# A change to a kernel

A Trainium2 kernel in raw Bass. Each change is traced through the code before it is run; then its result is given, and at the end why.

## The inputs

From the reference program:

~~~python
D_MODEL = 1024
BATCH = 1
SEQ = 256
DEPTH = 1
CHUNK = 64
RNN_WIDTH = 1024
RNN_BLOCKS = 16
RNN_BLOCK_DIM = RNN_WIDTH // RNN_BLOCKS
CONV_WIDTH = 4
LRU_C = 8.0
FOX_HEADS = 16
FOX_HEAD_DIM = 64
FOX_WIDTH = FOX_HEADS * FOX_HEAD_DIM
QUERY_BLOCK = 128
N_BRANCHES = 2
IN_COLS = 2 * RNN_WIDTH + 3 * FOX_WIDTH + FOX_HEADS + N_BRANCHES * D_MODEL
N_EXPERTS = 32
TOP_K = 4
D_FF = 1024
SWIGLU_LIMIT = 7.0
SWIGLU_ALPHA = 1.702
RMS_EPS = 1e-6
kernel_name = "hybrid_rglru_fox_moe_block"
_drawn_inputs = setup_inputs
def setup_inputs(seed: int = 0) -> dict:
    key = jax.random.key(seed)
    ks = jax.random.split(key, 24)
    f32 = jnp.float32
    nrm = lambda k, shape, scale: jax.random.normal(k, shape, f32) * scale
    u = jax.random.uniform(ks[9], (RNN_WIDTH,), f32, 0.9, 0.999)
    sig_l = u ** (1.0 / LRU_C)
    lru_lambda = jnp.log(sig_l) - jnp.log1p(-sig_l)
    return {
        "x": nrm(ks[0], (BATCH, SEQ, D_MODEL), 1.0),
        "g_mix": 1.0 + nrm(ks[1], (D_MODEL,), 0.02),
        "w_in": nrm(ks[2], (D_MODEL, IN_COLS), D_MODEL ** -0.5),
        "conv_w": nrm(ks[3], (CONV_WIDTH, RNN_WIDTH), CONV_WIDTH ** -0.5),
        "conv_b": nrm(ks[4], (RNN_WIDTH,), 0.01),
        "w_rg": nrm(ks[5], (RNN_BLOCKS, RNN_BLOCK_DIM, RNN_BLOCK_DIM), RNN_BLOCK_DIM ** -0.5),
        "b_rg": nrm(ks[6], (RNN_WIDTH,), 0.01),
        "w_ig": nrm(ks[7], (RNN_BLOCKS, RNN_BLOCK_DIM, RNN_BLOCK_DIM), RNN_BLOCK_DIM ** -0.5),
        "b_ig": nrm(ks[8], (RNN_WIDTH,), 0.01),
        "lru_lambda": lru_lambda,
        "b_f": 2.0 + nrm(ks[10], (FOX_HEADS,), 0.1),
        "w_lru_out": nrm(ks[11], (RNN_WIDTH, D_MODEL), RNN_WIDTH ** -0.5),
        "w_fox_out": nrm(ks[12], (FOX_WIDTH, D_MODEL), FOX_WIDTH ** -0.5),
        "w_o": nrm(ks[13], (D_MODEL, D_MODEL), D_MODEL ** -0.5),
        "g_ffn": 1.0 + nrm(ks[14], (D_MODEL,), 0.02),
        "w_router": nrm(ks[15], (D_MODEL, N_EXPERTS), D_MODEL ** -0.5),
        "b_router": nrm(ks[16], (N_EXPERTS,), 0.01),
        "w_gate_up": nrm(ks[17], (N_EXPERTS, D_MODEL, 2 * D_FF), D_MODEL ** -0.5),
        "b_gate_up": nrm(ks[18], (N_EXPERTS, 2 * D_FF), 0.01),
        "w_down": nrm(ks[19], (N_EXPERTS, D_FF, D_MODEL), D_FF ** -0.5),
        "b_down": nrm(ks[20], (N_EXPERTS, D_MODEL), 0.01),
        "g_final": 1.0 + nrm(ks[21], (D_MODEL,), 0.02),
    }
def setup_inputs(seed=0):
    import zlib
    import numpy as np
    out = dict(_drawn_inputs(seed))
    spreads = {}
    factors = {'b_rg': 26.616, 'b_ig': 25.74, 'b_gate_up': 8.0, 'b_down': 8.0, 'g_final': 20.972}
    for name, (base, spread) in spreads.items():
        noise = np.random.default_rng([zlib.crc32(name.encode()), seed]).standard_normal(out[name].shape)
        drawn = base * np.exp(spread * noise) if base else spread * noise
        out[name] = __import__('jax').numpy.asarray(drawn.astype(out[name].dtype))
    for name, factor in factors.items():
        out[name] = (out[name] * factor).astype(out[name].dtype)
    return out
~~~

## The kernel

This version passes the check below. Parts that the changes do not touch are left out, as marked.

~~~python
import math
from contextlib import ExitStack
import numpy as np
import concourse.bass as bass
from concourse import mybir
F32 = mybir.dt.float32
F32R = mybir.dt.float32r
I32 = mybir.dt.int32
ALU = mybir.AluOpType
ACT = mybir.ActivationFunctionType
AX = mybir.AxisListType
P = 128
S, D = 256, 1024
TT = S // P
KT = D // P
HEADS, HD = 16, 64
N_EXP, TOP_K, FF = 32, 4, 1024
# ... lines 18 to 24 left out
CHUNK = 2048
MIX_RING = 5
SLOTS = 64
ROUNDS = S // SLOTS
PAIRS = N_EXP // 2
GU_CHUNKS, DN_CHUNKS = KT, KT // 2
EXP_CHUNKS = GU_CHUNKS + DN_CHUNKS
ALL_CHUNKS = N_EXP * EXP_CHUNKS
C_LRU, C_K, C_Q, C_V, C_LG, C_GL, C_GF, C_WL, C_WF, C_WO = (4 * i for i in range(10))
# ... lines 34 to 42 left out
N_PLACES = 23
PAIR_AT = [1, 3, 5, 7, 9, 19, 21, 11, 13, 15, 17]
SINGLES = 12
QUAD_AT = [7, 19, 11, 15, 1]
FIRST = [0] + [p + i for p in PAIR_AT for i in range(2)]
# ... lines 48 to 64 left out
AFTER, COUNT, LOAD_OF, PLACE_OF, TOTAL = [], [], {}, {}, [0] * N_PLACES
_last = {}
for _i, (_h, _n, _p) in enumerate(LOADS):
    AFTER.append(max((_last.get(_p + _m, -1) for _m in range(_n))))
    TOTAL[_p] += 2 if _i in BY_HALVES or _i in FIRST_AGAIN else 1
    COUNT.append(TOTAL[_p])
    for _m in range(_n):
# ... lines 72 to 77 stand in the diff
                 w_lru_out, w_fox_out, w_o, g_ffn, w_router, b_router, w_gate_up, b_gate_up,
                 w_down, b_down, g_final, out):
    ctx = ExitStack()
    with ctx:
# ... lines 82 to 85 left out
        def sem(name):
            return ctx.enter_context(nc.semaphore(name))
        def alias(name, shape, dt, at):
            return nc.alloc_sbuf_tensor_at(name, shape, dt, offset=at)
        BUF = 4 * CHUNK
        PADDED = 4 * KT * (S + CONV - 1)
# ... lines 92 to 103 left out
        place_at = [take(PADDED if n == "lp" else BUF) for n in in_order]
        at = dict(zip(in_order, place_at))
# ... lines 106 to 118 left out
        R = alias("R", [P, KT, S], F32, r_at)
        I = alias("I", [P, KT, S], F32, i_at)
# ... lines 121 to 126 left out
        gl_at = take()
        GL = alias("GL", [P, KT, S], F32, gl_at)
        GF = alias("GF", [P, KT, S], F32, lp_at)
        probs_at = room("probs", 2 * 4 * 2 * 3 * P)
# ... lines 131 to 137 left out
        rest_row = sb("rest_row", [P, 1])
        same_half = sb("same_half", [P, P])
        rows = sb("rows", [NVEC, P])
# ... lines 141 to 159 left out
        mult = flat(lru_pad)[:, 0:2048].rearrange("p (j s) -> p j s", j=KT)
# ... lines 161 to 164 left out
        x2 = alias("x2", [P, TT, D], F32, hh_at)
        def as_read(t):
            return t.rearrange("q t (m i n) -> q t m i n", m=2, i=4)
        assert [place_at[p] for p in FIRST] == [at[n] for n in (
            "spare", "spare2", "spare3", "spare4", "spare5", "spare6", "spare7", "lg", "k", "v", "q", "mix0", "hl", "mix1", "lp",
            "xc", "mix2", "mix3", "whi0", "r", "i", "whi1", "mix4")]
        slot = [alias(f"slot{i}", [P, CHUNK], F32, p) for i, p in enumerate(place_at)]
        pairs = {i: alias(f"pair{i}", [P, 2 * CHUNK], F32, place_at[i]) for i in sorted({p for _, n, p in LOADS if n == 2})}
        quads = {i: alias(f"quad{i}", [P, 4 * CHUNK], F32, place_at[i]) for i in QUAD_AT}
        spill = 7
        yo = slot[5].rearrange("p (t d) -> p t d", t=TT)
        h2T_tail = alias("h2T_tail", [P, 2, S], F32, bias_at + 4 * 2 * P)
        def strips(c):
# ... lines 178 to 189 stand in the diff
        sig = flat(x_sb)[:, 512:1024]
        up = flat(x_sb)[:, 1024:1536]
        actT = gate.rearrange("p (j h s) -> p j h s", h=2, s=SLOTS)
        actT_late = alias("actT_late", [P, 512], F32, bias_at)[:, :].rearrange("p (j h s) -> p j h s", h=2, s=SLOTS)
        Y = flat(x_sb)[:, 1536:2048]
        actT_first = Y.rearrange("p (j h s) -> p j h s", h=2, s=SLOTS)
        Y_last = flat(GL)[:, 0:512]
        hg = flat(GL)[:, 0:1024].rearrange("p (k i s) -> p k i s", k=KT, i=2)
        selWT = flat(GL)[:, 1024:1536].rearrange("p (i n) -> p i n", i=2)
        sel = flat(GL)[:, 1536:1792].rearrange("p (t i s) -> p t i s", t=TT, i=2)
        selW = alias("selW", [P, TT, 2, P], F32, bias_at)
        onehot = alias("onehot", [P, 2, P], F32R, wr_at)
        EW = N_EXP + TOP_K
        lg, rep, top8, msk, expw = (sb(n, [P, TT, w]) for n, w in (("lg", EW), ("rep", EW), ("top8", 8), ("msk", N_EXP), ("expw", N_EXP)))
        tri, ones = (alias(n, [P, P], F32, at)[:, :] for n, at in (("tri", bias_at), ("ones", bias_at + 4 * P)))
# ... lines 205 to 210 left out
        pj = [bank("pj0"), bank("pj1")]
# ... lines 212 to 221 left out
        mix_loaded = [sem(f"mix{i}_loaded") for i in range(MIX_RING)]
        loaded = [sem(f"slot{i}_loaded") for i in range(N_PLACES)]
        x_loaded = [sem(f"x{t}_loaded") for t in range(TT)]
        rows_loaded, gatew_loaded, small_loaded, late_loaded, gfin_loaded = (
            sem(n) for n in ("rows_loaded", "gatew_loaded", "small_loaded", "late_loaded", "gfin_loaded"))
        ident_ready, pick_ready, preset, prefix_ready = (
            sem(n) for n in ("ident_ready", "pick_ready", "preset", "prefix_ready"))
        decay_stored, bias_masked = sem("decay_stored"), sem("bias_masked")
        bias_loaded = [sem(f"bias{i}_loaded") for i in range(2)]
        gp_step, act_step, dve_step = sem("gp_step"), sem("act_step"), sem("dve_step")
        chunk_done = sem("chunk_done")
        hi_ready, lo_front_ready, lo_back_ready = sem("hi_ready"), sem("lo_front_ready"), sem("lo_back_ready")
        act_evac, dve_evac = sem("act_evac"), sem("dve_evac")
        hT32_ready, hT_hi_ready, hT_lo_ready = sem("hT32_ready"), sem("hT_hi_ready"), sem("hT_lo_ready")
        y_hi_ready, y_lo_ready, o_hi_ready, o_lo_ready, m_hi_ready, m_lo_ready = (
            sem(n) for n in ("y_hi_ready", "y_lo_ready", "o_hi_ready", "o_lo_ready", "m_hi_ready", "m_lo_ready"))
        gmix_loaded, sumsq_ready, rms_ready, xs_ready, vec_psum, vec_ready, hT_psum, wr_ready = (
            sem(n) for n in ("gmix_loaded", "sumsq_ready", "rms_ready", "xs_ready", "vec_psum", "vec_ready", "hT_psum",
                             "wr_ready"))
        tap_ready = sem("tap_ready")
        half_chunk, x2_last = sem("half_chunk"), sem("x2_last")
        conv_even, conv_ready, gates_psum, ri_ready, loga_ready, tanh_ready, a_ready, mult2_ready, mult_ready = (
            sem(n) for n in ("conv_even", "conv_ready", "gates_psum", "ri_ready", "loga_ready", "tanh_ready", "a_ready",
                             "mult2_ready", "mult_ready"))
        lam_abs, lam_exp, gelu_ready, gl_ready, gf_ready, ylru_ready, scans_done, merged_ready = (
            sem(n) for n in ("lam_abs", "lam_exp", "gelu_ready", "gl_ready", "gf_ready", "ylru_ready", "scans_done", "merged_ready"))
# ... lines 248 to 255 stand in the diff
        sel_first, gathered_early, first_by_act, first_by_dve = sem("sel_first"), sem("gathered_early"), sem("first_by_act"), sem("first_by_dve")
        sel_ready, selw_ready, onehot_ready, gathered, hga_ready, hgb_ready, gate_ready, up_ready, sig_ready, glu_ready, act_ready = (
            sem(n) for n in ("sel_ready", "selw_ready", "onehot_ready", "gathered", "hga_ready", "hgb_ready", "gate_ready",
                             "up_ready", "sig_ready", "glu_ready", "act_ready"))
        selw_transposed, selwt_ready, act_transposed, actT_ready, y_ready, scattered = (
# ... lines 261 to 267 stand in the diff
        bank_done, norm_part = sem("bank_done"), sem("norm_part")
        block = ctx.enter_context(nc.Block())
        def mixer_chunk_src(c):
            g = c // 4 * 4
            if g == C_V:
                pair, half = divmod(c - g, 2)
                col = W_IN_COL[g] + pair * 2 * CC
                return w_in[half * D // 2:(half + 1) * D // 2, col:col + 2 * CC].rearrange("(k p) n -> p k n", p=P)
# ... lines 276 to 281 left out
        def _(sp):
            for t in range(TT):
                sp.dma_start(x_sb[:, t, :], x[0, t * P:(t + 1) * P, :]).then_inc(x_loaded[t], 16)
            def load_src(e, c, n):
# ... lines 286 to 294 stand in the diff
            free_after[lg_at] = lambda: sp.wait_ge(ylru_ready, 1)
            free_after[k_at] = lambda: sp.wait_ge(s_psum, HEADS)
# ... lines 297 to 300 left out
            free_after[xc_at] = lambda: (sp.wait_ge(m_hi_ready, 5), sp.wait_ge(m_lo_ready, 5))
            free_after[whi_at[0]] = lambda: sp.wait_ge(chunk_done, MIX_CHUNKS - 1)
# ... lines 303 to 318 stand in the diff
                sp.dma_start(bias[head % 2][:, :], decay_rows[head:head + 1, :].broadcast_to([P, 3 * P])).then_inc(bias_loaded[head % 2], 16)
            for c in range(MIX_CHUNKS):
# ... lines 321 to 333 left out
                if c == C_V + 3:
# ... lines 335 to 337 left out
                    sp.wait_ge(decay_stored, 32)
                    load_bias(0)
# ... lines 340 to 345 stand in the diff
                        for h in range(2):
# ... lines 347 to 357 stand in the diff
                if part == 0:
                    sp.wait_ge(half_chunk, 3)
                else:
                    sp.wait_ge(chunk_done, MIX_CHUNKS)
                for load in BY_HALVES:
                    h, _, p = LOADS[load]
                    cols = slice(part * CHUNK // 2, (part + 1) * CHUNK // 2)
                    sp.dma_start(slot[p][:, cols], load_src(*ORDER[h], 1)[:, cols]).then_inc(loaded[p], 16)
            for load in FIRST_AGAIN:
                h, _, p = LOADS[load]
                sp.wait_ge(gates_read, AFTER[load] + 1)
                sp.dma_start(slot[p][:, 0:CHUNK // 2], load_src(*ORDER[h], 1)[:, 0:CHUNK // 2]).then_inc(loaded[p], 16)
                sp.wait_ge(chunk_done, MIX_CHUNKS + AFTER[load] + 1)
                sp.dma_start(slot[p][:, CHUNK // 2:], load_src(*ORDER[h], 1)[:, CHUNK // 2:]).then_inc(loaded[p], 16)
            for load in range(FIRST_AGAIN[-1] + 1, len(LOADS) - 1):
                load_expert(load)
            h, _, p = LOADS[-1]
            sp.wait_ge(chunk_done, MIX_CHUNKS + AFTER[-1] + 1)
            for part, landed in enumerate((loaded[p], end_loaded)):
                cols = slice(part * CHUNK // 2, (part + 1) * CHUNK // 2)
                sp.dma_start(slot[p][:, cols], load_src(*ORDER[h], 1)[:, cols]).then_inc(landed, 16)
            sp.wait_ge(chunk_done, MIX_CHUNKS + N_PLACES + 1)
            sp.dma_start(gfin_b, g_final.rearrange("(a n) -> a n", a=1).broadcast_to([P, D])).then_inc(gfin_loaded, 16)
            sp.wait_ge(flag_ready, 1)
            over = sp.value_load(flag_i[0:1, 0:1], min_val=0, max_val=1)
            with sp.If(over > 0):
                sp.wait_ge(chunk_done, MIX_CHUNKS + ALL_CHUNKS)
                with sp.Fori(1, ROUNDS) as r:
                    with sp.Fori(0, N_EXP) as e:
                        for c in range(EXP_CHUNKS):
                            sp.wait_ge(chunk_done, r * ALL_CHUNKS + e * EXP_CHUNKS + (MIX_CHUNKS + c - EXP_CHUNKS + 1))
                            sp.dma_start(slot[spill + c][:, :], load_src(e, c, 1)).then_inc(loaded[spill + c], 16)
# ... lines 390 to 396 left out
        def _(g):
            steps = [0]
            def link(ins):
                steps[0] += 1
                ins.then_inc(gp_step, 1)
                g.wait_ge(gp_step, steps[0])
# ... lines 403 to 414 left out
            for h in (0, SLOTS):
                g.memset(same_half[h:h + SLOTS, h:h + SLOTS], 1.0).then_inc(pick_ready, 1)
                g.wait_ge(pick_ready, 2 + h // SLOTS)
            g.iota(iota[:, :, :], pattern=[[0, 2], [1, SLOTS]], base=1, channel_multiplier=0,
                   allow_small_or_imprecise_dtypes=True).then_inc(pick_ready, 1)
# ... lines 420 to 425 stand in the diff
                g.affine_select(out=ends, in_=ends, compare_op=ALU.is_ge, fill=MASKED, base=0, pattern=[[0, 2], [-1, P]],
                                channel_multiplier=1).then_inc(bias_masked, 1)
            g.wait_ge(o_hi_ready, 1)
            g.tensor_tensor(hT_lo[:, 0:6, :], Q[:, 0:6, :], hT_hi[:, 0:6, :].bitcast(F32), ALU.subtract).then_inc(o_lo_ready, 1)
            g.wait_ge(logits_ready, HEADS)
            g.wait_ge(s_psum, HEADS)
            g.memset(ones, 1.0).then_inc(prefix_ready, 1)
# ... lines 433 to 442 stand in the diff
            def link(ins):
                steps[0] += 1
                ins.then_inc(act_step, 1)
                act.wait_ge(act_step, steps[0])
            act.dma_start(rows[V_GMIX:V_GMIX + KT, :], g_mix.rearrange("(j p) -> j p", p=P)).then_inc(gmix_loaded, 16)
            for src, r0 in ((conv_b, V_CONVB), (b_rg, V_BRG), (b_ig, V_BIG), (lru_lambda, V_LAM)):
                act.dma_start(rows[r0:r0 + KT, :], src.rearrange("(j p) -> j p", p=P)).then_inc(rows_loaded, 16)
            act.dma_start(g2[:, :], g_ffn.rearrange("(m n) -> m n", m=2)).then_inc(rows_loaded, 16)
            act.dma_start(rows[8:40, :], conv_w.rearrange("w (j p) -> (w j) p", p=P)).then_inc(rows_loaded, 16)
# ... lines 452 to 456 left out
            act.activation(stat[:, 2:3], stat[:, 0:1], ACT.Sqrt, scale=1.0 / D, bias=epsc[:, 0:1]).then_inc(rms_ready, 1)
# ... lines 458 to 461 left out
            act.activation(stat[:, 3:4], stat[:, 1:2], ACT.Sqrt, scale=1.0 / D, bias=stat[:, 7:8]).then_inc(rms_ready, 1)
            def evac(c):
# ... lines 464 to 466 left out
                if g == C_V:
                    if j % 2:
                        for t in range(TT):
                            act.activation(V[:, t, (j - 1) * CC:(j + 1) * CC], v_banks[j // 2][t][:, :], ACT.Identity).then_inc(act_evac, 1)
# ... lines 471 to 475 left out
                act.activation(dst, src, ACT.Identity).then_inc(act_evac, 1)
            def split(c):
# ... lines 478 to 480 left out
                act.activation(w_hi[c % 2][:, :, :], mix[c % MIX_RING].rearrange("p (k n) -> p k n", k=KT),
                               ACT.Identity).then_inc(hi_ready, 1)
# ... lines 483 to 494 left out
            for b in range(4):
                act.wait_ge(hT_psum, b + 1)
                for j in (2 * b, 2 * b + 1):
                    ins = act.activation(hT_hi[:, j, :], xT_bank[b][:, j % 2 * S:(j % 2 + 1) * S], ACT.Identity,
                                         scale=vec[:, V_GMIX + j:V_GMIX + j + 1])
# ... lines 500 to 504 left out
            act.activation(lru_pad[:, 1, CONV - 1:], gb[:, 0:S], ACT.Identity).then_inc(act_evac, 1)
            act.wait_ge(hT_lo_ready, 4)
            for j in range(KT):
                act.activation(hT32[:, j, :], xT_bank[j // 2][:, j % 2 * S:(j % 2 + 1) * S], ACT.Identity,
                               scale=vec[:, V_GMIX + j:V_GMIX + j + 1]).then_inc(hT32_ready, 1)
# ... lines 510 to 515 left out
            act.activation(f_parts, pt[:, 0:S], ACT.Identity).then_inc(f_parts_ready, 1)
# ... lines 517 to 533 left out
            for s in range(HEADS + 2):
# ... lines 535 to 538 left out
                if s == 1:
                    act.activation(a_sq, R[:, :, :], ACT.Exp, scale=2.0).then_inc(tanh_ready, 1)
# ... lines 541 to 549 left out
                if s % 2 == 0 and s >= 4:
                    j = s // 2 - 2
                    act.wait_ge(o_psum, 2 * j + 2)
                    act.activation(Q[:, j, :], ob[j % 2][:, 0:S], ACT.Identity).then_inc(o_evac, 1)
                if s == 3:
                    act.wait_ge(mult2_ready, 1)
                    act.activation(mult, mult, ACT.Sqrt, scale=-1.0).then_inc(mult_ready, 1)
# ... lines 557 to 559 left out
                if s == 10:
                    act.wait_ge(ylru_ready, 1)
                    act.wait_ge(scans_done, 1)
                    act.activation(y_hi[:, :, :], XC[:, :, :], ACT.Identity).then_inc(y_hi_ready, 1)
# ... lines 564 to 566 left out
                if s == 16:
# ... lines 568 to 570 left out
                    act.activation(hT_hi[:, 0:6, :], Q[:, 0:6, :], ACT.Identity).then_inc(o_hi_ready, 1)
            act.wait_ge(o_psum, HEADS)
            act.activation(Q[:, KT - 1, :], ob[1][:, 0:S], ACT.Identity).then_inc(o_evac, 1)
            act.wait_ge(o_evac, KT)
            act.activation(hT_hi[:, 6:8, :], Q[:, 6:8, :], ACT.Identity).then_inc(o_hi_ready, 1)
# ... lines 576 to 578 left out
            for j in range(3):
# ... lines 580 to 582 left out
                act.activation(y_hi[:, 2 * j:2 * j + 2, :], mg[:, 2 * j:2 * j + 2, :], ACT.Identity).then_inc(m_hi_ready, 1)
            for j in (KT - 2, KT - 1):
                act.wait_ge(merged_ready, j - 2)
                act.activation(y_hi[:, j, :], mg[:, j, :], ACT.Identity).then_inc(m_hi_ready, 1)
            after_chunk(C_WF + 3)
            for c in range(4):
# ... lines 589 to 592 left out
                for t in range(TT):
                    if c == 3:
                        act.wait_ge(x2_last, t + 1)
                    if c:
                        act.wait_ge(sumsq2, TT * (c - 1) + t + 1)
                    act.activation(sq[t].rearrange("p (i n) -> p i n", i=4), strips(c)[:, t, :, :], ACT.Square,
                                   accum_out=stat[:, 48 + 4 * t + c:49 + 4 * t + c]).then_inc(sumsq2, 1)
                    if c == 3:
                        act.wait_ge(h2T_psum, 3 + 2 * t)
                        act.activation(x_sb[:, :, 2 * CC + t * P:2 * CC + (t + 1) * P],
                                       acc[1][0][:, :].rearrange("p (a b) -> p a b", a=2)[:, :, t * P:(t + 1) * P],
                                       ACT.Identity).then_inc(h2T_ready, 1)
                        act.wait_ge(sumsq2_ready, t + 1)
                        act.activation(stat[:, 22 + t:23 + t], stat[:, 20 + t:21 + t], ACT.Sqrt, scale=1.0 / D,
                                       bias=epsc[:, 0:1]).then_inc(rms2, 1)
                if c == 2:
                    for half in range(2):
# ... lines 610 to 619 stand in the diff
            for i in range(2):
                ins = act.activation(onehot[:, i, :], same_half[:, :], ACT.Identity, scale=pick[:, i:i + 1])
            ins.then_inc(onehot_ready, 1)
            act.wait_ge(table_sets, 1)
            act.activation(nothing, epsc[:, 0:1], ACT.Exp).then_inc(table_sets, 1)
            for t in range(TT):
                act.wait_ge(neg_top, t + 1)
                act.activation(expw[:, t, :], lg[:, t, TOP_K:], ACT.Exp, bias=stat[:, 30 + t:31 + t]).then_inc(exp_top, 1)
            act.wait_ge(vec_ready, 2)
            def hg_copy(p):
                act.wait_ge(gathered, p * 2 + 1)
                for k in range(KT // 2):
                    ins = act.activation(hg[:, k, :, :], ga[:, k * P:(k + 1) * P].rearrange("p (i s) -> p i s", i=2), ACT.Identity,
                                         scale=gain[:, k // 4, k % 4:k % 4 + 1])
                ins.then_inc(hga_ready, 1)
            def sigmoid_of(n):
                act.wait_ge(gate_ready, n + 1)
                act.activation(sig, gate, ACT.Sigmoid, scale=ALPHA).then_inc(sig_ready, 1)
            def actT_copy(n, to=actT, src=pj[0]):
                act.wait_ge(act_transposed, n + 1)
                act.activation(to, src[:, :].rearrange("p (j h s) -> p j h s", h=2, s=SLOTS), ACT.Identity).then_inc(actT_ready, 1)
            def selWT_copy(p, src=pj[1]):
                act.wait_ge(selw_transposed, p + 1)
                act.activation(selWT, src[:, :].rearrange("p (i n) -> p i n", i=2), ACT.Identity).then_inc(selwt_ready, 1)
            def Y_copy(n, chunks=None):
                act.wait_ge(chunk_done, n * EXP_CHUNKS + (MIX_CHUNKS + EXP_CHUNKS) if chunks is None else chunks)
                act.activation(Y, gb[:, :], ACT.Identity).then_inc(y_ready, 1)
            def first_copy(j, ready):
                for k in (2 * j, 2 * j + 1):
# ... lines 649 to 655 stand in the diff
            first_copy(2, first_by_act)
            act.wait_ge(table_sets, 2)
            act.activation(nothing, epsc[:, 0:1], ACT.Sigmoid).then_inc(table_sets, 1)
# ... lines 659 to 663 left out
            Y_copy(0, MIX_CHUNKS + 2 * GU_CHUNKS + DN_CHUNKS)
# ... lines 665 to 683 left out
            act.activation(Y, gb[:, :], ACT.Identity).then_inc(y_ready, 1)
# ... lines 685 to 708 left out
            act.activation(stat[:, 64:65], stat[:, 63:64], ACT.Sqrt, scale=1.0 / D, bias=stat[:, 72:73]).then_inc(rms3, 1)
# ... lines 710 to 715 left out
            act.activation(stat[:, 65:66], stat[:, 75:76], ACT.Sqrt, scale=1.0 / D, bias=stat[:, 73:74]).then_inc(rms3, 1)
# ... lines 717 to 720 left out
        def _(dve):
            v = nc.vector
            steps = [0]
            def link(ins):
                steps[0] += 1
                ins.then_inc(dve_step, 1)
                dve.wait_ge(dve_step, steps[0])
            v.memset(epsc[:, :], RMS_EPS).then_inc(preset, 1)
            v.memset(wf[:, :, HEADS:], 0.0).then_inc(preset, 1)
            for i in range(4):
                v.memset(rest_row[i * N_EXP:(i + 1) * N_EXP, :], float(i % 2)).then_inc(rest_row_ready, 1)
            dve.wait_ge(rest_row_ready, 4)
# ... lines 733 to 962 left out
            def mask(t):
                link(v.match_replace(rep[:, t, :], top8[:, t, :], lg[:, t, :], -BIG))
                v.tensor_tensor(msk[:, t, :], rep[:, t, TOP_K:], lg[:, t, TOP_K:], ALU.not_equal).then_inc(mask_ready, 1)
            def negate_top(t):
                v.tensor_scalar(stat[:, 30 + t:31 + t], top8[:, t, TOP_K:TOP_K + 1], -1.0, None, ALU.mult).then_inc(neg_top, 1)
            def positions(t):
                dve.wait_ge(mask_ready, t + 1)
                dve.wait_ge(pos_psum, t + 1)
# ... lines 971 to 982 left out
            def combine_weights():
                dve.wait_ge(exp_top, TT)
# ... lines 985 to 1010 left out
            def build_sel_at(p, marks):
                v.tensor_tensor(sel, iota[:, :, :].unsqueeze(1).broadcast_to([P, TT, 2, SLOTS]),
                                pos[:, :, bass.ds(p * 2, 2)].unsqueeze(3).broadcast_to([P, TT, 2, SLOTS]),
                                ALU.is_equal).then_inc(marked, 1)
                dve.wait_ge(marked, marks + 1)
                v.tensor_tensor(sel.rearrange("p t i s -> p t (i s)"), sel.rearrange("p t i s -> p t (i s)"),
                                stat[:, 26:28].unsqueeze(2).broadcast_to([P, TT, P]), ALU.mult).then_inc(sel_ready, 1)
            def weigh_sel_at(p, marks):
                wide = [P, 2, 2, SLOTS]
                halves = [selW[:, t, :, :].rearrange("p i (u s) -> p i u s", u=2) for t in range(TT)]
                for t in range(TT):
                    v.tensor_tensor(halves[t], iota[:, :, :].unsqueeze(1).broadcast_to(wide),
                                    pos[:, t, bass.ds(p * 2, 2)].unsqueeze(2).unsqueeze(3).broadcast_to(wide),
                                    ALU.is_equal).then_inc(marked, 1)
                dve.wait_ge(marked, marks + 3)
                for t in range(TT):
                    ins = v.tensor_tensor(halves[t], halves[t],
                                          comb[:, t, bass.ds(p * 2, 2)].unsqueeze(2).unsqueeze(3).broadcast_to(wide), ALU.mult)
                ins.then_inc(selw_ready, 1)
            def hg_copy(p):
                dve.wait_ge(gathered, p * 2 + 2)
                v.tensor_tensor(hg[:, KT // 2:, :, :].rearrange("p i e s -> p i (e s)"),
                                gb[:, :].rearrange("p (i n) -> p i n", i=4),
                                gain[:, 1, :].unsqueeze(2).broadcast_to([P, KT // 2, P]), ALU.mult).then_inc(hgb_ready, 1)
            def glu_of(n, chunks=None):
                dve.wait_ge(chunk_done, n * EXP_CHUNKS + (MIX_CHUNKS + GU_CHUNKS) if chunks is None else chunks)
                v.tensor_scalar(gate, pj[0][:, :], LIMIT, None, ALU.min).then_inc(gate_ready, 1)
                v.tensor_scalar(up, pj[1][:, :], LIMIT, -LIMIT, ALU.min, ALU.max).then_inc(up_ready, 1)
                dve.wait_ge(gate_ready, n + 1)
                dve.wait_ge(sig_ready, n + 1)
                v.tensor_tensor(gate, gate, sig, ALU.mult).then_inc(glu_ready, 1)
                dve.wait_ge(up_ready, n + 1)
# ... lines 1043 to 1049 stand in the diff
            logits(1)
            mask(1)
            negate_top(0)
# ... lines 1053 to 1055 left out
            combine_weights()
            v.tensor_reduce(stat[:, 36:37], pos[:, :, :], AX.XY, ALU.max).then_inc(maxp_ready, 1)
            def first_copy(j, ready):
# ... lines 1059 to 1065 stand in the diff
            dve.wait_ge(gathered, 2)
            first_copy(3, first_by_dve)
            build_sel(1)
            for n in range(N_EXP):
                glu_of(n, {1: MIX_CHUNKS + 2 * GU_CHUNKS, N_EXP - 1: MIX_CHUNKS + ALL_CHUNKS - 2 * DN_CHUNKS}.get(n))
# ... lines 1071 to 1073 left out
                if n % 2 and p < PAIRS:
# ... lines 1075 to 1079 left out
                    dve.wait_ge(chunk_done, n * EXP_CHUNKS + (MIX_CHUNKS + GU_CHUNKS + 1))
# ... lines 1081 to 1128 left out
        def _(pe):
            mm = nc.tensor.matmul
# ... lines 1131 to 1136 left out
            nc.tensor.transpose(gb[:, 0:KT], rows[V_GMIX:V_GMIX + KT, :], ident[0:KT, 0:KT]).then_inc(vec_psum, 1)
# ... lines 1138 to 1175 left out
            def chunk(c):
# ... lines 1177 to 1185 left out
                for a, k in order:
# ... lines 1187 to 1193 left out
                    for n, (w, x_) in enumerate(((w_hi[b], a_hi), (w_hi[b], a_lo), (w_lo[r], a_hi))):
# ... lines 1195 to 1198 left out
                        to = gb[:, 0:S] if c == C_WF + 3 and a else pj[b][:, a * S:(a + 1) * S]
# ... lines 1200 to 1315 left out
            def last_chunk():
# ... lines 1317 to 1319 left out
                for t in range(TT):
                    for k in range(KT):
                        if t == 0 and k == KT // 2:
                            pe.wait_ge(lo_back_ready, MIX_CHUNKS - 1)
                        if t == 0 and k == KT - 2:
                            pe.wait_ge(h2T_ready, 2)
# ... lines 1326 to 1330 left out
                        if t == 1 and k == KT - 1:
                            pe.wait_ge(h2T_ready, 3)
                            route(2, 0)
                            pe.wait_ge(h2T_last, 1)
                            route(3, 0).then_inc(router_psum, 1)
# ... lines 1336 to 1356 left out
            pe.wait_ge(mask_ready, 1)
            mm(pos_at[0], tri, msk[:, 0, :], start=True, stop=True).then_inc(pos_psum, 1)
            mm(pos_at[1], ones, msk[:, 0, :], start=True, stop=False)
            pe.wait_ge(h2T_ready, 4)
            route(2, 1)
            pe.wait_ge(h2T_last, 2)
            route(3, 1).then_inc(router_psum, 1)
# ... lines 1364 to 1369 left out
            def gather_half(b):
                for k in range(b * KT // 2, (b + 1) * KT // 2):
                    for t in range(TT):
                        last = mm((ga, gb)[b][:, k % 4 * P:(k % 4 + 1) * P], x2[:, t, k * P:(k + 1) * P], sel[:, t, :, :],
                                  start=(t == 0), stop=(t == TT - 1))
                last.then_inc(gathered, 1)
            def gate_up_bias(i, start=True):
                for b in range(2):
                    mm(pj[b][:, :], onehot[:, i, :], bgu[:, b * 512:(b + 1) * 512], start=start, stop=False, skip_group_check=not start)
            def gate_up(i, chunk_at, pair=None, between=None):
                if pair != 0:
                    gate_up_bias(i)
                for c in range(GU_CHUNKS):
# ... lines 1383 to 1388 left out
                    if pair == 0 and c % 4 < 2:
                        pe.wait_ge(first_by_act, c // 2 + c % 2 + 1)
# ... lines 1391 to 1404 stand in the diff
                    last.then_inc(chunk_done, 1)
            def transpose_selW(to=pj[1]):
                for i in range(2):
                    for t in range(TT):
                        last = nc.tensor.transpose(to[:, (i * TT + t) * P:(i * TT + t + 1) * P], selW[:, t, i, :], ident[:, :])
                last.then_inc(selw_transposed, 1)
            def transpose_act(to=pj[0]):
                for j in range(4):
                    last = nc.tensor.transpose(to[:, j * P:(j + 1) * P],
                                               up.rearrange("p (r i) -> p i r", i=4)[:, j, :], ident[:, :])
                last.then_inc(act_transposed, 1)
            def down_bias(i, to=gb):
                mm(to[:, :], onehot[:, i, :], bdn[:, :], start=True, stop=False)
            def down(i, chunk_at, actT=actT, to=gb, which=range(DN_CHUNKS), second_half=None):
                for c in which:
                    w = chunk_at(GU_CHUNKS + c)
# ... lines 1421 to 1446 left out
            pe.wait_ge(mask_ready, 2)
            mm(pos_at[1], tri, msk[:, 1, :], start=False, stop=True).then_inc(pos_psum, 1)
# ... lines 1449 to 1453 left out
            def chunk_of(n, c):
                h = PLACE[n, c]
                load = LOAD_OF[h]
                if h == LOADS[load][0]:
                    pe.wait_ge(loaded[PLACE_OF[h]], 16 * COUNT[load])
                first, n_halves, p = LOADS[load]
                return {1: slot, 2: pairs, 4: quads}[n_halves][p][:, bass.ts(h - first, CHUNK)]
# ... lines 1461 to 1470 left out
            gather_half(0)
            transpose_max()
# ... lines 1473 to 1479 stand in the diff
            pe.wait_ge(act_ready, 2)
            transpose_act()
# ... lines 1482 to 1490 left out
            for n in range(2, N_EXP - 1):
                p, i = divmod(n, 2)
# ... lines 1493 to 1537 left out
            down(1, lambda c: chunk_of(N_EXP - 1, c), to=ga, which=range(1, DN_CHUNKS), second_half=lambda: pe.wait_ge(end_loaded, 16))
# ... lines 1539 to 1543 left out
            with pe.If(over > 0):
                with pe.Fori(1, ROUNDS) as r:
                    with pe.Fori(0, PAIRS) as p:
# ... lines 1547 to 1553 left out
                        for i in range(2):
                            n = r * N_EXP + p * 2 + i
                            def chunk_at(c):
                                pe.wait_ge(loaded[spill + c], n * 16 + 16 * (TOTAL[spill + c] - N_EXP + 1))
# ... lines 1558 to 1587 left out
~~~

## The check

Each version is built for the chip and then run in the instruction-level simulator with its race detector on. The run must end, and the outputs must be finite and agree with the reference within bounds. A version can fail by a data race, a semaphore race, a deadlock, NaN or inf, wrong values, a read of memory that it has not written, or a refusal by the build. The simulator fills memory that was never written with NaN and refuses most reads of bytes that still belong to an earlier tile. The race detector takes semaphore waits and drains, with what follows from them, as order. Queue order serves between TensorE's matmuls and transposes, except in the row-tile case below; on another engine it does not order a compute instruction's write after an earlier compute instruction's read, whatever the distance. It also counts as data races, when nothing orders them, two engines on one PSUM bank and 32-partition quadrant, reads included; two matmuls from different row tiles of one tiling mode into one bank and quadrant; and two Pool instructions in which different Q7 cores both read or both write the same 16 partitions, the cores being counted from each operand's start partition. A wait on an engine's compute instruction covers its earlier compute instructions. Most reads of SBUF or PSUM bytes last written under another tensor's name are refused, padding included.

## Change 1, to the kernel above

~~~diff
--- before.py
+++ after.py
@@ -72,6 +72,7 @@
         _last[_p + _m] = _h + _m
         LOAD_OF[_h + _m], PLACE_OF[_h + _m] = _i, _p + _m
 EARLY = {12: 0, 14: 1, 16: 2, 18: 3, 20: 4, 22: 5, 24: 6, 29: 7, 33: 8, 36: 9, 37: 10}
+RAW_LOADS = range(4, 7)
 NVEC = 72
 V_GMIX, V_CONVW, V_CONVB, V_BRG, V_BIG, V_LAM, V_GFFN = 0, 8, 40, 48, 56, 64, 72
 def hybrid_block(nc, x, g_mix, w_in, conv_w, conv_b, w_rg, b_rg, w_ig, b_ig, lru_lambda, b_f,
@@ -178,12 +179,13 @@
             return as_read(x2)[:, :, c // 2, :, c % 2 * 64:c % 2 * 64 + 64]
         def h2T_at(k):
             return x_sb[:, k % 2, k // 2 * S:(k // 2 + 1) * S] if k < KT - 2 else h2T_tail[:, k % 2, :]
-        raw = alias("raw", [P, 1536], F32, probs_at)
-        bgu_raw, bdn_raw = raw[:, 0:1024], raw[:, 1024:1536]
+        made_at, part_at, raw_at = (place_at[FIRST[load]] for load in RAW_LOADS)
+        bgu_raw, bdn_raw = alias("bgu_raw", [P, 2 * D], F32, raw_at), alias("bdn_raw", [P, 512], F32, part_at)
+        bgu_part, bdn_part = alias("bgu_part", [P, 1024], F32R, part_at + 4 * 512), alias("bdn_part", [P, 512], F32R, part_at + 4 * 1536)
+        made = alias("made", [P, 1536], F32R, made_at)
+        bias_rows = nc.dram_tensor("bias_rows", [P, 1536], F32, kind="Internal").ap()
         bgu = alias("bgu", [P, 1024], F32R, probs_at)
         bdn = alias("bdn", [P, 512], F32R, probs_at + 4 * 1024)
-        bgu_part = alias("bgu_part", [P, 1024], F32R, gl_at + 4 * 1024)
-        bdn_part = alias("bdn_part", [P, 512], F32R, gl_at + 4 * 512)
         gfin_b = slot[0][:, 0:D]
         junk = [slot[0][:, D:2 * D], yo[:, 1, :]]
         gate = flat(x_sb)[:, 0:512]
@@ -248,8 +250,8 @@
         f_parts_ready, f_psum, f_exp, cum_ready, s_psum, logits_ready, exp_ready, p_ready, pt_psum, pt_ready, o_psum, o_evac = (
             sem(n) for n in ("f_parts_ready", "f_psum", "f_exp", "cum_ready", "s_psum", "logits_ready", "exp_ready", "p_ready", "pt_psum",
                              "pt_ready", "o_psum", "o_evac"))
-        sumsq2, sumsq2_ready, rms2, bgu_part_ready, bgu_split, rest_row_ready, h2T_psum, h2T_ready, router_psum, neg_top, exp_top, mask_ready, pos_psum = (
-            sem(n) for n in ("sumsq2", "sumsq2_ready", "rms2", "bgu_part_ready", "bgu_split", "rest_row_ready", "h2T_psum", "h2T_ready", "router_psum", "neg_top",
+        sumsq2, sumsq2_ready, rms2, bias_made, bias_stored, rest_row_ready, h2T_psum, h2T_ready, router_psum, neg_top, exp_top, mask_ready, pos_psum = (
+            sem(n) for n in ("sumsq2", "sumsq2_ready", "rms2", "bias_made", "bias_stored", "rest_row_ready", "h2T_psum", "h2T_ready", "router_psum", "neg_top",
                              "exp_top", "mask_ready", "pos_psum"))
         comb_ready, maxp_ready, maxT_psum, flag_ready = (
             sem(n) for n in ("comb_ready", "maxp_ready", "maxT_psum", "flag_ready"))
@@ -261,7 +263,7 @@
             sem(n) for n in ("selw_transposed", "selwt_ready", "act_transposed", "actT_ready", "y_ready",
                              "scattered"))
         moe_round = sem("moe_round")
-        bdn_split, table_sets, h2T_last, marked = sem("bdn_split"), sem("table_sets"), sem("h2T_last"), sem("marked")
+        bias_back, table_sets, h2T_last, marked = sem("bias_back"), sem("table_sets"), sem("h2T_last"), sem("marked")
         sumsq3, rms3, final_ready, out_stored, end_loaded, gates_read = (
             sem(n) for n in ("sumsq3", "rms3", "final_ready", "out_stored", "end_loaded", "gates_read"))
         first_hi, first_lo_back = sem("first_hi"), sem("first_lo_back")
@@ -286,9 +288,8 @@
                 if c < GU_CHUNKS:
                     rows, i0 = w_gate_up[bass.ds(e, 1), c // 4 * 4 * P:(c // 4 + 1) * 4 * P, :], c % 4
                 else:
-                    j, i0 = divmod(c - GU_CHUNKS, 2)
-                    rows = w_down[bass.ds(e, 1), 4 * j * P:4 * (j + 1) * P, :]
-                return rows.rearrange("e (p i) n -> p (e i n)", i=4)[:, i0 * CHUNK:(i0 + n) * CHUNK]
+                    rows, i0 = w_down[bass.ds(e, 1), :, :], c - GU_CHUNKS
+                return rows.rearrange("e (p i) n -> p (e i n)", p=P)[:, i0 * CHUNK:(i0 + n) * CHUNK]
             free_after = {mix_at[i]: (lambda c=MIX_CHUNKS - MIX_RING + i: sp.wait_ge(chunk_done, c + 1)) for i in range(MIX_RING)}
             for name in ("spare", "spare2", "spare3", "spare4", "spare5", "spare6", "spare7"):
                 free_after[at[name]] = lambda: None
@@ -303,16 +304,14 @@
             def load_expert(load):
                 h, n, p = LOADS[load]
                 e, c = ORDER[h]
+                if load == RAW_LOADS[0]:
+                    sp.wait_ge(bias_stored, 16)
                 if AFTER[load] < 0:
                     free_after[place_at[p]]()
                 else:
                     sp.wait_ge(chunk_done, MIX_CHUNKS + AFTER[load] + 1)
                 to = {1: slot, 2: pairs, 4: quads}[n][p]
-                if n < 4 or c < GU_CHUNKS:
-                    sp.dma_start(to[:, :], load_src(e, c, n)).then_inc(loaded[p], 16)
-                else:
-                    sp.dma_start(to[:, :].rearrange("p (m x) -> p m x", m=2),
-                                 w_down[bass.ds(e, 1), :, :].rearrange("e (m p i) n -> p (e m) (i n)", m=2, p=P)).then_inc(loaded[p], 16)
+                sp.dma_start(to[:, :], load_src(e, c, n)).then_inc(loaded[p], 16)
             def load_bias(head):
                 if head >= 2:
                     sp.wait_ge(logits_ready, head - 1)
@@ -340,6 +339,14 @@
                     load_bias(1)
                 elif C_V + 5 <= c < C_V + 3 + HEADS:
                     load_bias(c - (C_V + 3))
+                if c == 10:
+                    for i in range(4):
+                        group = slice(i * N_EXP, (i + 1) * N_EXP)
+                        sp.dma_start(bgu_raw[group, :], b_gate_up).then_inc(late_loaded, 16)
+                        sp.dma_start(bdn_raw[group, :], b_down[:, i // 2 * 512:(i // 2 + 1) * 512]).then_inc(late_loaded, 16)
+                if c == 16:
+                    sp.wait_ge(bias_made, 3)
+                    sp.dma_start(bias_rows, made[:, :].bitcast(F32)).then_inc(bias_stored, 16)
                 if c == 7:
                     for w, first in ((w_rg, 0), (w_ig, 1)):
                         heads = w.rearrange("(j two) i o -> two i j o", two=2)
@@ -347,11 +354,8 @@
                             o0 = HD * ((first + h) % 2)
                             sp.dma_start(gate_w[HD * h:HD * h + HD, :, o0:o0 + HD], heads[h]).then_inc(gatew_loaded, 16)
             load_expert(len(EARLY))
-            for i in range(4):
-                sp.dma_start(bgu_raw[i * N_EXP:(i + 1) * N_EXP, :].rearrange("e (q n) -> e q n", q=2),
-                             b_gate_up.rearrange("e (q h n) -> h e q n", q=2, h=2)[i // 2]).then_inc(late_loaded, 16)
-            for i in range(4):
-                sp.dma_start(bdn_raw[i * N_EXP:(i + 1) * N_EXP, :], b_down[:, i // 2 * 512:(i // 2 + 1) * 512]).then_inc(late_loaded, 16)
+            sp.dma_start(bgu[:, :].bitcast(F32), bias_rows[:, 0:1024]).then_inc(bias_back, 16)
+            sp.dma_start(bdn[:, :].bitcast(F32), bias_rows[:, 1024:]).then_inc(bias_back, 16)
             for load in range(len(EARLY) + 1, BY_HALVES[0]):
                 load_expert(load)
             for part in range(2):
@@ -420,6 +424,19 @@
             g.wait_ge(first_hi, 2)
             g.tensor_tensor(w_lo[0][:, KT // 2:, :], mix[0][:, CHUNK // 2:].rearrange("p (k n) -> p k n", k=KT // 2),
                             w_hi[0][:, KT // 2:, :].bitcast(F32), ALU.subtract).then_inc(first_lo_back, 1)
+            def of_half(u):
+                return bgu_raw[SLOTS * u:SLOTS * (u + 1), :].rearrange("p (q r u j) -> p u q r j", q=2, u=2, j=4)[:, u]
+            def in_order_of(t, u):
+                return t[SLOTS * u:SLOTS * (u + 1), 0:1024].rearrange("p (q r j) -> p q r j", q=2, j=4)
+            g.wait_ge(rest_row_ready, 4)
+            g.wait_ge(late_loaded, 128)
+            link(g.tensor_scalar(bdn_part[:, :], bdn_raw[:, :], rest_row[:, 0:1], None, ALU.mult))
+            g.tensor_tensor(made[:, 1024:], bdn_raw[:, :], bdn_part[:, :].bitcast(F32), ALU.subtract).then_inc(bias_made, 1)
+            g.wait_ge(bias_made, 1)
+            for u in range(2):
+                link(g.tensor_scalar(in_order_of(bgu_part, u), of_half(u), rest_row[SLOTS * u:SLOTS * (u + 1), 0:1], None, ALU.mult))
+                g.tensor_tensor(in_order_of(made, u), of_half(u), in_order_of(bgu_part, u).bitcast(F32), ALU.subtract).then_inc(bias_made, 1)
+                g.wait_ge(bias_made, u + 2)
             for head in range(HEADS):
                 g.wait_ge(bias_loaded[head % 2], 16 * (head // 2 + 1))
                 ends = bias[head % 2][:, :].rearrange("p (b n) -> p b n", b=3)[:, 0:3:2, :]
@@ -433,10 +450,6 @@
             g.wait_ge(prefix_ready, 1)
             g.affine_select(out=tri, in_=ones, compare_op=ALU.is_gt, fill=0.0, base=0,
                             pattern=[[1, P]], channel_multiplier=-1).then_inc(prefix_ready, 1)
-            g.wait_ge(bgu_part_ready, 1)
-            g.tensor_tensor(bgu[:, :], bgu_raw, bgu_part[:, :].bitcast(F32), ALU.subtract).then_inc(bgu_split, 1)
-            g.wait_ge(bgu_part_ready, 2)
-            g.tensor_tensor(bdn[:, :], bdn_raw, bdn_part[:, :].bitcast(F32), ALU.subtract).then_inc(bdn_split, 1)
         @block.scalar
         def _(act):
             steps = [0]
@@ -610,10 +623,6 @@
                         act.wait_ge(h2T_psum, half + 1)
                         act.activation(x_sb[:, :, half * CC:(half + 1) * CC], acc[0][half][:, :].rearrange("p (a b) -> p a b", a=2),
                                        ACT.Identity).then_inc(h2T_ready, 1)
-                    act.wait_ge(late_loaded, 128)
-                    act.wait_ge(rest_row_ready, 4)
-                    act.activation(bgu_part[:, :], bgu_raw, ACT.Identity, scale=rest_row[:, 0:1]).then_inc(bgu_part_ready, 1)
-                    act.activation(bdn_part[:, :], bdn_raw, ACT.Identity, scale=rest_row[:, 0:1]).then_inc(bgu_part_ready, 1)
                     act.activation(nothing, epsc[:, 0:1], ACT.Sqrt).then_inc(table_sets, 1)
             act.wait_ge(pick_ready, 3)
             act.wait_ge(router_psum, TT)
@@ -649,7 +658,6 @@
                     ins = act.activation(hg[:, k, :, :], quarter_bank[j][:, k % 2 * P:(k % 2 + 1) * P].rearrange("p (i s) -> p i s", i=2),
                                          ACT.Identity, scale=gain[:, k // 4, k % 4:k % 4 + 1])
                     ins.then_inc(ready, 1)
-            act.wait_ge(bdn_split, 1)
             act.wait_ge(gathered_early, 1)
             first_copy(0, first_by_act)
             act.wait_ge(gathered, 1)
@@ -1043,7 +1051,6 @@
                 dve.wait_ge(glu_ready, n + 1)
                 v.scalar_tensor_tensor(up, up, 1.0, gate, ALU.add, ALU.mult).then_inc(act_ready, 1)
             dve.wait_ge(pick_ready, 4)
-            dve.wait_ge(bgu_split, 1)
             positions(0)
             select(0, 0).then_inc(sel_first, 1)
             rms_inverse(1)
@@ -1059,7 +1066,6 @@
                 v.tensor_tensor(hg[:, 2 * j:2 * j + 2, :, :].rearrange("p k i s -> p k (i s)"),
                                 quarter_bank[j][:, 0:2 * P].rearrange("p (k n) -> p k n", k=2),
                                 gain[:, j // 2, j % 2 * 2:j % 2 * 2 + 2].unsqueeze(2).broadcast_to([P, 2, P]), ALU.mult).then_inc(ready, 1)
-            dve.wait_ge(bdn_split, 1)
             dve.wait_ge(gathered_early, 2)
             first_copy(1, first_by_dve)
             weigh_sel(0)
@@ -1391,14 +1397,15 @@
                     elif pair == 0 and c % 2 == 0:
                         pe.wait_ge(first_by_dve, c // 4 + 1)
                     if pair == 0 and c == 2:
-                        pe.wait_ge(bgu_split, 1)
+                        pe.wait_ge(bias_back, 32)
                         pe.wait_ge(onehot_ready, 1)
                         gate_up_bias(0, start=False)
                     if c == KT // 2 and pair:
                         pe.wait_ge(hgb_ready, pair)
                     for q in range(4):
                         h = SLOTS * (q % 2)
-                        last = mm(pj[q // 2][h:h + SLOTS, :], hg[:, c, i, :], w[:, q * 512:(q + 1) * 512],
+                        halves = w[:, q // 2 * D:(q // 2 + 1) * D].rearrange("p (r u j) -> p u r j", u=2, j=4)
+                        last = mm(pj[q // 2][h:h + SLOTS, :].rearrange("p (r j) -> p r j", j=4), hg[:, c, i, :], halves[:, q % 2],
                                   start=(pair == 0 and c == 0), stop=(c == GU_CHUNKS - 1), skip_group_check=(pair == 0))
                         if pair == 0 and c < len(FIRST_AGAIN) and q == 1:
                             last.then_inc(gates_read, 1)
@@ -1473,7 +1480,6 @@
             pe.wait_ge(gate_ready, 1)
             pe.wait_ge(up_ready, 1)
             gate_up(1, lambda c: chunk_of(1, c), between=early_transposes)
-            pe.wait_ge(bdn_split, 1)
             pe.wait_ge(actT_ready, 1)
             down_bias(0)
             down(0, lambda c: chunk_of(0, c), actT_first)
~~~

### Trace

1. Diff in order.
 - `RAW_LOADS = range(4, 7)` is new.
 - `raw` at `probs_at` and both `*_part` tensors in GL go. `bgu_raw`, `bdn_raw`, `bgu_part`, `bdn_part` and `made` now lie in three slots, and DRAM `bias_rows` is new.
 - Semaphores `bgu_part_ready`, `bgu_split`, `bdn_split` become `bias_made`, `bias_stored`, `bias_back`.
 - `load_src` cuts w_down as (p i) with 8 rows per partition, and the quad special case goes.
 - SP loads raw biases at c=10, stores `made` at c=16, and reads it back after load 11.
 - Pool splits the biases before its mask loop; its later split goes.
 - ACT loses the two part copies and a wait; DVE loses two waits; PE loses one and waits `bias_back`.
 - `gate_up` reads the moving operand as (r u j).

2. Does the new w_down order still meet the activations? Partition p holds rows 8p to 8p+7. Chunk c covers i0 = c, 2048 columns, so rows 8p+2c and 8p+2c+1. In `gate_up`, `halves[:, q % 2]` takes columns 8r+4u+j, with u = q%2, r in 0..127, j in 0..3, and writes them at PSUM column 4r+j, partitions 64u on. `transpose_act` takes column 4r+j for fixed j into partition r. So actT[j, h=u] holds f = 8r+4u+j. The old order was 512h+4r+j against rows 512(c//2)+4p+2(c%2)+{0,1}. New row 8p+2c+{0,1} equals 8p+4(c//2)+2(c%2)+{0,1}: c=0 gives u=0, j=0,1; c=1 gives u=0, j=2,3; c=3 gives u=1, j=2,3. The (j, h) used at each chunk position is therefore the same, and `down` can stay. Its body is partly left out, but its inputs keep their meaning.

3. Load shapes. For a quad at c=8, n=4, i0=0: columns 0:8192, which is 8 rows of 1024, all of w_down. The old form put m=0 then m=1 in the same columns, so chunk positions hold. A gate/up quad is untouched: 512 rows over 128 partitions still gives i=4. The last load splits columns 0:1024 and 1024:2048, one row i each, as `second_half` expects. The overflow loop uses the same `load_src` and `gate_up`, so it changes with them.

4. Is `FIRST_AGAIN` still safe? It overwrites columns 0:1024 after `gates_read`, incremented at q == 1. New q=0,1 read `w[:, 0:D]` and q=2,3 read `w[:, D:2D]`. That is the same boundary, so the increment covers both readers of the first half.

5. Matmul operands: out [64, 128, 4], contiguous in one 2 KiB bank; moving [128, 128, 4] with step 8; 512 columns. `sel[:, t, :, :]` already serves with two free dimensions, though contiguous ones. Start and stop flags do not change.

6. Bias order. Each group of 32 rows now holds whole b_gate_up rows. `of_half(u)` factors 2048 as q=2, r=128, u=2, j=4 and keeps one u on partitions 64u to 64u+63; `in_order_of` puts it at 512q+4r+j. `gate_up_bias` takes columns 512b on, and `same_half` sends partitions 64u on to output half u. That agrees with step 2. `rest_row` is 0,1,0,1 by group, so even groups get the rounded value and odd groups the remainder. The bdn halves use i//2 as before.

7. Slot bytes. FIRST[4..6] are places 4, 5, 6: spare5, spare6, spare7 by the assert. `made` takes 6144 of 8192; `part_at` holds 2048 + 4096 + 2048 = 8192; `bgu_raw` takes 8192. All 128 rows of raw are written by four DMAs each, and `made` is filled in columns 0:1024 for u=0 and 1 and 1024:1536 in full. No read finds unwritten bytes. The spares' `free_after` is `lambda: None`; lines placing other names there are left out, and nothing printed uses them earlier.

8. When are the three slots reused? EARLY gives load 4 at c=20, load 5 at 22, load 6 at 24. Load 4 first waits `bias_stored` 16, and the store itself waited `bias_made` 3, the last Pool instruction. So raw, part and made are all finished with before any overwrite, and loads 5 and 6 follow on the same waiting sequencer. The LOADS table is left out.

9. Could the Pool pieces race? For u=1 the operands start at partition 64, so core 0 serves 64..79, while the full-width instructions use core 4 there. The GPSIMD page of the Trainium skill says consecutive Pool instructions are no barrier between cores. Following the waits: bdn scalar via `link`; subtract, then `g.wait_ge(bias_made, 1)`; u=0 scalar via `link`, subtract, wait 2; u=1 scalar via `link`, subtract, wait 3. Each instruction is waited on before the next, so the shift of cores is ordered. SBUF only, so Pool has no PSUM operand, and three free dimensions already occur in `weigh_sel_at`, though on another engine.

10. Deadlock? Pool needs `rest_row_ready` 4, from DVE's first lines, and `late_loaded` 8×16 = 128, from c=10. SP blocks at c=16 for `bias_made` 3. Head 0's bias was issued at c=15 and is masked after the split; the split needs nothing that SP issues after c=10. `load_bias(2)` at c=17 waits `logits_ready` 1, which comes after Pool has moved on. No cycle appears.

11. Read back. Load 4's wait on `bias_stored` precedes both DMAs, which the DMA page demands for a read of another DMA's output. Both sides are F32 through bitcast, so no cast on a hardware queue arises, and bits already rounded in `made` survive. Destination: 6144 bytes at `probs_at`, the same bytes and same SP position as old `raw`, after load 11 and after load 10's q release. Whether every reader of probs is ordered there rests on lines left out; the span and place did not move. Names: written and read as bgu and bdn.

12. PE waits `bias_back` 32 at c=2 of pair 0, before the first bgu read, and 32 is both DMAs in full. `down_bias(0)` comes later on the same queue, so bdn is covered. SP reaches the DMAs without any expert progress.

13. Removed waits. `bgu_split` before `select` and `bdn_split` before `first_copy` guarded GL bytes holding the part tensors, now elsewhere. Is GL's older use still ordered before `sel` and `hg`? `positions(0)` waits `pos_psum`, which PE raises after the router work built on x2, itself downstream of `merged_ready`; `first_copy` waits `gathered` or `gathered_early`, later still. `selW` over tri and ones is preceded by the pos matmuls, whose `pos_psum` DVE waits on; that covers Pool's writes to tri as well, as PE must consume them. ACT's dropped waits served only its dropped copies.

14. Weighing: indices, byte spans and counts agree. The riskiest new access is load 4 overwriting `made`, closed by `sp.wait_ge(bias_stored, 16)`; next is the F32-typed DMA into bgu that feeds an F32R matmul, where the Trainium skill states no rule about the producer. Left over is hidden use of the spares. The forecast is a pass.

Verdict before the run: it passes the check (chance of passing: 82 in 100).

### Result

The version passed the check.

## Why change 1 passed

A near version failed with a data race:

~~~text
RaceCondition: Serialization hazard (Pool instruction with Q7 core 0 reading SBUF partitions 64-79 then Pool instruction with Q7 core 4 reading SBUF partitions 64-79): the earlier instruction is Pool instruction #23 and engine Pool is only synchronized with Pool instructions through #22 when the current instruction issues; two Q7 cores both reading, or both writing, the same 16 SBUF partitions at the same time can corrupt data and hang the Pool engine (seen on trn2 hardware). Make the Pool engine wait for the earlier instruction's completion before it issues the current one.
Earlier instruction:
[cut]
~~~

From that version to this one:

~~~diff
--- before.py
+++ after.py
@@ -185,5 +185,4 @@
         made = alias("made", [P, 1536], F32R, made_at)
         bias_rows = nc.dram_tensor("bias_rows", [P, 1536], F32, kind="Internal").ap()
-        bias_all = alias("bias_all", [P, 1536], F32, probs_at)
         bgu = alias("bgu", [P, 1024], F32R, probs_at)
         bdn = alias("bdn", [P, 512], F32R, probs_at + 4 * 1024)
@@ -356,5 +355,6 @@
                             sp.dma_start(gate_w[HD * h:HD * h + HD, :, o0:o0 + HD], heads[h]).then_inc(gatew_loaded, 16)
             load_expert(len(EARLY))
-            sp.dma_start(bias_all[:, :], bias_rows).then_inc(bias_back, 16)
+            sp.dma_start(bgu[:, :].bitcast(F32), bias_rows[:, 0:1024]).then_inc(bias_back, 16)
+            sp.dma_start(bdn[:, :].bitcast(F32), bias_rows[:, 1024:]).then_inc(bias_back, 16)
             for load in range(len(EARLY) + 1, BY_HALVES[0]):
                 load_expert(load)
@@ -433,7 +433,9 @@
             link(g.tensor_scalar(bdn_part[:, :], bdn_raw[:, :], rest_row[:, 0:1], None, ALU.mult))
             g.tensor_tensor(made[:, 1024:], bdn_raw[:, :], bdn_part[:, :].bitcast(F32), ALU.subtract).then_inc(bias_made, 1)
+            g.wait_ge(bias_made, 1)
             for u in range(2):
                 link(g.tensor_scalar(in_order_of(bgu_part, u), of_half(u), rest_row[SLOTS * u:SLOTS * (u + 1), 0:1], None, ALU.mult))
                 g.tensor_tensor(in_order_of(made, u), of_half(u), in_order_of(bgu_part, u).bitcast(F32), ALU.subtract).then_inc(bias_made, 1)
+                g.wait_ge(bias_made, u + 2)
             for head in range(HEADS):
                 g.wait_ge(bias_loaded[head % 2], 16 * (head // 2 + 1))
@@ -1396,5 +1398,5 @@
                         pe.wait_ge(first_by_dve, c // 4 + 1)
                     if pair == 0 and c == 2:
-                        pe.wait_ge(bias_back, 16)
+                        pe.wait_ge(bias_back, 32)
                         pe.wait_ge(onehot_ready, 1)
                         gate_up_bias(0, start=False)
~~~

The new Pool split mixes two partition starts. Its `u=1` instructions start at partition 64, so core 0 serves 64-79. The full-width instructions around them start at 0, so core 4 serves 64-79. The GPSIMD page says consecutive Pool instructions are no barrier between cores. The check counts two cores reading the same 16 partitions as a race, and the message says it can corrupt data and hang the engine.

The line that keeps this right is `g.wait_ge(bias_made, u + 2)`, which at `u=1` waits for 3.

The near version lacks the three-count chain of `bias_made` waits. Its last `u=1` subtract was issued with nothing behind it except `g.wait_ge(bias_loaded[head % 2], ...)`, which is a DMA wait. The message cuts off the instruction text, so the pair is likely that subtract (#23, core 0) and the first `affine_select` of the mask loop (core 4). "Synchronized ... through #22" fits the `link` wait on the `u=1` `tensor_scalar`. Earlier hand-overs were covered: the `link` after each `tensor_scalar` waits on an instruction later than the preceding subtract, and `u=0` touches only partitions 0-63.

On a chip. No chip run of this version is shown, and a pass in the simulator leaves that open.

The trace in hindsight. The forecast was right. Step 9 decided it: it saw core 0 and core 4 on 64-79 and closed the hazard with the waits, ending at 3.
Step 1 is false in "ACT loses the two part copies and a wait": three waits go, on `late_loaded`, `rest_row_ready` and `bdn_split`.
Step 13 is false in "ACT's dropped waits served only its dropped copies": `bdn_split` stood before `first_copy(0, first_by_act)` and so before `first_copy(2, first_by_act)`, whose `hg` write at GL columns 512 to 767 it guarded, since `bdn_part` lay in GL columns 512 to 1023; `first_copy(0, first_by_act)` itself writes only columns 0 to 255.
Steps 2, 7, 8, 11 and 13 leaned on left-out lines. The pass settles, for the simulator, step 7's doubt about the spares, step 11's about readers of probs and step 14's about F32 data feeding F32R.

To carry over. When Pool work at a partition offset such as 64 is placed beside full-width Pool work, check that Pool has a wait for the last offset instruction, or an explicit drain, before the next full-width one; a wait on the semaphore of a DMA that was issued with no wait for that instruction behind it does not give that order.
